# A change to a kernel

A Trainium2 kernel in raw Bass. Each change is traced through the code before it is run; then its result is given, and at the end why.

## The inputs

From the reference program:

~~~python
D_MODEL = 1024
BATCH = 1
SEQ = 256
DEPTH = 2
N_MIXERS = 3
D_PLE = 256
NORM_EPS = 1e-6
Q_BLOCK = 128
NEG_INF = -1e30
MLA_HEADS = 16
MLA_Q_RANK = 384
MLA_KV_RANK = 256
MLA_NOPE = 64
MLA_ROPE = 32
MLA_V = 64
ROPE_THETA = 10000.0
DIL_PATTERNS = ((128, 1), (512, 4), (2048, 16))
DIL_GROUPS = len(DIL_PATTERNS)
DIL_HEADS = 16
DIL_HEAD_DIM = 64
REL_BUCKETS = 32
REL_MAX_DIST = 2048
FOX_HEADS = 16
FOX_HEAD_DIM = 64
D_FF = -(-8 * D_MODEL // (3 * 256)) * 256
HEAD_DIM = 64
N_MIX_HEADS = D_MODEL // HEAD_DIM
CONV_WIDTH = D_MODEL // 4
CONV_GROUPS = CONV_WIDTH // HEAD_DIM
RET_HEADS = (N_MIX_HEADS - CONV_GROUPS) // 2
MOBA_HEADS = N_MIX_HEADS - CONV_GROUPS - RET_HEADS
RET_WIDTH = RET_HEADS * HEAD_DIM
MOBA_WIDTH = MOBA_HEADS * HEAD_DIM
IN_COLS = 4 * RET_WIDTH + 3 * MOBA_WIDTH + 3 * CONV_WIDTH
CONV_K = 3
RET_CHUNK = 128
MOBA_BLOCK = 256
MOBA_TOPK = 3
MOBA_Q_CHUNK = 16
REL_MAX_DIST_2 = 128
ROPE_BASE = 10000.0
DN_ALPHA = (2.0 * DEPTH) ** 0.25
def setup_inputs(seed=0):
    out = dict(first_inputs(seed))
    for name, value in second_inputs(seed + 1).items():
        if name != "x":
            out[name + "_2"] = value
    return out
def setup_inputs(seed=0):
    import zlib
    import numpy as np
    out = dict(_drawn_inputs(seed))
    spreads = {}
    factors = {'rel_bias_2': 4.709}
    for name, (base, spread) in spreads.items():
        noise = np.random.default_rng([zlib.crc32(name.encode()), seed]).standard_normal(out[name].shape)
        drawn = base * np.exp(spread * noise) if base else spread * noise
        out[name] = jnp.asarray(drawn.astype(out[name].dtype))
    for name, factor in factors.items():
        out[name] = (out[name] * factor).astype(out[name].dtype)
    return out
~~~

## The kernel

This version passes the check below. Parts that the changes do not touch are left out, as marked.

~~~python
from contextlib import ExitStack, contextmanager
import math
import numpy as np
import concourse.bass as bass
from concourse import mybir
F32 = mybir.dt.float32
F32R = mybir.dt.float32r
I32 = mybir.dt.int32
BF16 = mybir.dt.bfloat16
ALU = mybir.AluOpType
ACT = mybir.ActivationFunctionType
AX = mybir.AxisListType
P = 128
SEQ = 256
TB = SEQ // P
# ... lines 16 to 24 left out
HOLD = 3
LANES = 3
MLA_Q, MLA_KV, NOPE, ROPE, MLA_V = 384, 256, 64, 32, 64
MLA_A = MLA_Q + MLA_KV + ROPE
MLA_HD = NOPE + ROPE
MLA_GROUP = 4
MLA_STEPS = 16 // MLA_GROUP
DIL = ((128, 1), (512, 4), (2048, 16))
NG = len(DIL)
PAIRS = 8
HD = 64
RH = 6
RW = RH * HD
BUCKETS = 32
CAUSAL_W = P + 2 * P
SPAN = 3 * P
NEG = -1e30
RMS_EPS, LN_EPS = 1e-6, 1e-5
ALPHA = 4.0 ** 0.25
MLA_WIDTHS = (3 * MLA_GROUP * MLA_HD, 2 * MLA_GROUP * NOPE, 2 * MLA_GROUP * MLA_V)
DIL_WIDTHS = (W, W, W, 3 * 384, 3 * 384, 2 * 384)
PROJ_N, FFN_OUT_N = KT // 2, FT // 2
TAIL1 = PROJ_N + FT + FFN_OUT_N + PROJ_N + 1
TAIL2 = PROJ_N + FT + FFN_OUT_N
MIX2_WIDTHS = (W,) * 9 + (3 * 384, 3 * 384, 2 * 384) + (W,) * 3
STAGES = (
    ("w_mla_a", 1, (W, W, W)),
    ("w_mla_heads", MLA_STEPS, MLA_WIDTHS),
    ("w_tail0", TAIL1 // GROUP, (W,) * GROUP),
    ("w_dil", PAIRS, DIL_WIDTHS),
    ("w_tail1", TAIL1 // GROUP, (W,) * GROUP),
    ("w_mix2", 1, MIX2_WIDTHS),
    ("w_tail2", TAIL2 // GROUP, (W,) * GROUP), ("w_tail2b", 1, (W,) * (TAIL2 % GROUP)),
    ("w_mix3", 1, MIX2_WIDTHS),
    ("w_tail3", TAIL2 // GROUP, (W,) * GROUP), ("w_tail3b", 1, (W,) * (TAIL2 % GROUP)),
)
CHUNKS = sum(n * len(ws) for _, n, ws in STAGES)
C_MLA_A = 0
PIECES = tuple((0, kt * BANK, BANK, kt) for kt in range(4)) + tuple((1, kt * BANK, BANK, kt) for kt in range(4)) + (
    (2, 0, 4 * (MLA_A - BANK), 0), (2, 4 * (MLA_A - BANK), 4 * (MLA_A - BANK), 4))
C_MLA = 3
C_ROWS = C_MLA + 3 + SLOTS
K_FIRST_AT = 1
WARM = 12
C_TAIL0 = C_MLA + MLA_STEPS * 3
C_DIL = C_TAIL0 + TAIL1
C_TAIL1 = C_DIL + PAIRS * 6
C_L2 = C_TAIL1 + TAIL1
C_L3 = C_L2 + len(MIX2_WIDTHS) + TAIL2
FIRST = (C_TAIL0, C_TAIL1, C_L2 + len(MIX2_WIDTHS), C_L3 + len(MIX2_WIDTHS))
C_WO = FIRST
C_IN = tuple(c + PROJ_N for c in FIRST)
C_OUT = tuple(c + FT for c in C_IN)
C_GATE = tuple(c + FFN_OUT_N for c in C_OUT[:2])
C_PROJ = tuple(c + PROJ_N for c in C_GATE)
C_MIX = (C_MLA_A, C_DIL, C_L2, C_L3)
TURN_TILES = (0, 5, 8, 8, 8, 8, 8, 8, 3, 8, 8, 3, 8)
(T_MLA, T_MLA_C, T_FFN0, T_PLE0, T_DIL, T_FFN1, T_PLE1,
 T_MIX2, T_RET2, T_FFN2, T_MIX3, T_RET3, T_FFN3) = range(len(TURN_TILES))
T_FFN = (T_FFN0, T_FFN1, T_FFN2, T_FFN3)
C_PARTS = (range(0, 1), range(1, 3), range(3, 5))
# ... lines 86 to 92 stand in the diff
Y_AT = {("wo", 0): (3, 5), ("wo", 1): (0, 3), ("out", 0): (0, 4), ("out", 1): (0, 4), ("out", 2): (0, 4), ("out", 3): (0, 4)}
PAIRS_AT = ((4, 5), (6, 7), (2, 3))
ROWS_AT = {T_FFN0: ((3, 4), (5, 6)), T_DIL: ((4,), (6,)), T_FFN1: ((0, 1), (3, 6)),
           T_FFN2: ((6, 7), (0, 1)), T_FFN3: ((6, 7), (0, 1))}
TURNED_AT = {t: (1, 3) if t == T_DIL else (2, 3, 0, 1) for t in ROWS_AT}
TWOS = {t: len(at[0]) for t, at in ROWS_AT.items()}
TWOS_BEFORE = {t: sum(TWOS[u] for u in ROWS_AT if u < t) for t in ROWS_AT}
BEGUN = {t: 2 * n for t, n in TWOS.items()}
BEGUN_BEFORE = {t: 2 * n for t, n in TWOS_BEFORE.items()}
D_NEAR, D_FAR = (1, 5), (3, 6)
D_TILE = (0, 1, 0)
PAIRED = tuple(FT - BEGUN[t] for t in T_FFN)
FIRST_OF = {T_FFN0: C_IN[0], T_DIL: C_DIL, T_FFN1: C_IN[1], T_FFN2: C_IN[2], T_FFN3: C_IN[3]}
R_AT = {T_FFN0: 7, T_DIL: 5, T_FFN1: 7}
BIAS_AT = ((7, 0), (7, 32), (7, 64), (7, 96))
GAINED = (T_MLA, T_MLA_C, T_FFN0, T_DIL, T_FFN1)
YS = (("wo", 0), ("out", 0), ("proj", 0), ("wo", 1), ("out", 1), ("proj", 1), ("wo", 2), ("out", 2), ("wo", 3), ("out", 3))
LN_YS = YS[6:]
def turn_at(t):
    return TURN_AT.get(t, (4, 5, 6, 7))
def turn_parts(t, tb):
    for k in range(TURN_HALVES[t]):
        b = tb * TURN_HALVES[t] + k
        yield b, turn_at(t)[b], C_PARTS[k] if t == T_MLA_C else range(4 * k, min(4 * k + 4, TURN_TILES[t]))
def y_at(name, l):
    return Y_AT.get((name, l), (0, 2))
def y_chunk(name, l):
    return {"wo": lambda: C_WO[l] + PROJ_N, "out": lambda: C_OUT[l] + FFN_OUT_N, "proj": lambda: C_PROJ[l] + 1}[name]() - 1
def rows_before(t):
    return 2 * TB * sum(u not in (T_RET2, T_RET3) for u in range(T_FFN0, t))
def rows_of(t, tb, half):
    return rows_before(t) + 2 * tb + half + 1
def build(nc, x, xT, pT, positions, inv_freq, gain_fm, gain_rows, onehot, rel_table, rel_table_2, causal, decay,
          ret_cos, ret_sin, ffn_conv, mix_conv, identity, weights, out):
    heads_all = NG * 16 + RH
    bias_rows = nc.dram_tensor("bias_rows", [heads_all, SPAN], F32, kind="Internal").ap()
    bias_tiles = nc.dram_tensor("bias_tiles", [heads_all, P, 2 * P], F32, kind="Internal").ap()
    ctx = ExitStack()
    with ctx:
        def sb(name, shape, dt=F32, at=ctx):
            return at.enter_context(nc.sbuf_tensor(name, shape, dt))
        def sem(name):
            return ctx.enter_context(nc.semaphore(name))
        with ExitStack() as part:
            raw = sb("raw", [P, SLOTS, W], F32, part)
        w_lo = sb("w_lo", [P, SLOTS, W], F32R)
        w_hi = sb("w_hi", [P, SLOTS, W], F32R)
        h = sb("h", [P, TB, D])
        t1 = sb("t1", [P, TB, D])
        xt_both = sb("xt_both", [P, 2, KT, SEQ], F32R)
        xt_hi, xt_lo = xt_both[:, 0], xt_both[:, 1]
        ot_hi = sb("ot_hi", [P, KT, SEQ], F32R)
        ot_lo = sb("ot_lo", [P, KT, SEQ], F32R)
        p_raw = sb("p_raw", [P, 2, 2, SEQ])
        gbuf = sb("gbuf", [P, 2, D])
        ident = sb("ident", [P, P])
        mask = sb("mask", [P, CAUSAL_W])
        gains = sb("gains", [P, len(GAINED), KT])
        fconv = sb("fconv", [P, 2, FT, 3])
        mconv = sb("mconv", [P, 2, 2, 3])
        rcos = sb("rcos", [P, TB, HD // 2])
# ... lines 154 to 156 left out
        inv_f = sb("inv_f", [P, ROPE // 2])
        cos_p = sb("cos_p", [P, TB, ROPE // 2])
        sin_p = sb("sin_p", [P, TB, ROPE // 2])
# ... lines 160 to 180 left out
        with ExitStack() as part:
            oneh = sb("oneh", [BUCKETS + 1, NG + 1, SPAN], F32, part)
            brow = sb("brow", [96 + RH, NG + 1, SPAN], F32, part)
            ang = sb("ang", [P, 3, TB, ROPE // 2], F32, part)
            a_rows = sb("a_rows", [P, TB, MLA_A], F32, part)
            k_rot = sb("k_rot", [P, TB, ROPE], F32, part)
            rtmp = sb("rtmp", [P, 4, TB, MLA_GROUP, ROPE // 2], F32, part)
# ... lines 188 to 219 left out
        psum = ctx.enter_context(nc.psum_tensor("psum", [P, 8, BANK], F32))
# ... lines 221 to 229 left out
        def table_of(tab, turns, t, kt):
            return tab[:, turns.index(t), kt:kt + 1]
# ... lines 232 to 255 left out
        bias_src_in = sem("bias_src_in")
# ... lines 257 to 286 left out
        ang_ready = sem("ang_ready")
# ... lines 288 to 346 left out
        dve_step = sem("dve_step")
# ... lines 348 to 350 left out
        def _(sp):
# ... lines 352 to 376 left out
            sp.dma_start(oneh[:, :, :], onehot).then_inc(bias_src_in, 16)
            sp.wait_ge(table_set, 1)
            sp.dma_start(table[0:BUCKETS, 0:NG * 16], rel_table).then_inc(bias_src_in, 16)
            sp.dma_start(table[0:BUCKETS, NG * 16:], rel_table_2).then_inc(bias_src_in, 16)
# ... lines 381 to 447 left out
        def _(pe):
# ... lines 449 to 465 left out
            def arrive(t, tb, kt):
                if t == T_MLA_C and kt in (0, 1):
                    pe.wait_ge(xt_ready, BANKS_BEFORE[t] + tb * TURN_HALVES[t] + kt + 1)
                elif t not in (None, T_MLA_C) and kt % 4 == 0:
# ... lines 470 to 489 left out
            def begin_tiles(t, c, then):
                twos = TWOS[t]
                def part(k, views, tb, midway=lambda: None):
                    tok = slice(tb * P, (tb + 1) * P)
                    bank = ROWS_AT[t][tb][k]
                    for half, (hi, lo) in enumerate(views):
                        for j in range(KT // 2):
                            kt = half * KT // 2 + j
                            arrive(t, tb, kt)
                            ins = split_x(psum[:, bank, :], xt_hi[:, kt, tok], xt_lo[:, kt, tok],
# ... lines 500 to 527 left out
            def tiles_product(c, bank):
                hi, lo = chunk(c, 2 * P)
                for half in range(2):
                    f = slice(half * P, (half + 1) * P)
                    for kt in range(KT):
                        ins = split_w(psum[:, bank, half * SEQ:(half + 1) * SEQ], hi[:, kt, f], lo[:, kt, f],
                                      xt_hi[:, kt, :], xt_lo[:, kt, :], kt == 0, kt == KT - 1)
                ins.then_inc(chunk_used, 1)
            def paired_product(c, banks, second=lambda: None):
# ... lines 537 to 544 left out
                for f, both in parts:
                    for kt in range(KT):
                        mm(both[:, 0], lo[:, kt, f], xt_hi[:, kt, :], False, False)
# ... lines 548 to 623 left out
            xt = (xt_hi, xt_lo)
            def ffn(l):
# ... lines 626 to 641 left out
                    wide_chunk(C_OUT[l], m, FFN_OUT_N, (ht_hi, ht_lo), y_at("out", l),
                               second=(lambda: pe.wait_ge(hidden_ready, l * FT + FT - 2)) if m == 0 else lambda: None)
                pe.wait_ge(hidden_ready, l * FT + FT)
                wide_end(C_OUT[l], FFN_OUT_N, (ht_hi, ht_lo), y_at("out", l), (T_PLE0, T_PLE1, T_MIX3, None)[l], l >= 2)
            ot = (ot_hi, ot_lo)
            def wo(l, m):
                wide_chunk(C_WO[l], m, PROJ_N, ot, y_at("wo", l), l >= 2)
            def wo_part(l, m):
                hi, lo = chunk(C_WO[l] + m, D)
                return lambda tb, midway=None: wide_block(tb, m, hi, lo, PROJ_N, ot, y_at("wo", l), False, midway)
            def ple(l, t, then):
                gate_at, proj_at = (0, 2), (4, 6)
                def gate_part(m, hi, lo, tb):
                    arrive(t, tb, 0)
                    arrive(t, tb, 4)
                    return wide_block(tb, m, hi, lo, PROJ_N, xt, gate_at)
                begin(t, range(C_GATE[l], C_GATE[l] + 3), D, gate_part)
                gate3 = chunk(C_GATE[l] + 3, D)
                wide_block(0, 3, *gate3, PROJ_N, xt, gate_at).then_inc(gate0_ready, 1)
                pe.wait_ge(p_ready, l + 1)
                proj = chunk(C_PROJ[l], D)
                wide_block(0, 0, *proj, 1, ot, proj_at).then_inc(y0_ready, 1)
                wide_block(1, 3, *gate3, PROJ_N, xt, gate_at).then_inc(chunk_used, 1)
                turn_block(then, 0)
                wide_block(1, 0, *proj, 1, ot, proj_at).then_inc(chunk_used, 1)
            def a_first(kt):
                pe.wait_ge(x_lo_ready, kt + 1)
                pe.wait_ge(piece_hi, kt + 1)
                c, at, n, _ = PIECES[kt]
                cols, start, stop = slice(at, at + n), kt == 0, kt == KT - 1
                hi, lo = w_hi[:, c, cols], w_lo[:, c, cols]
                for tb in range(TB):
                    tok = slice(tb * P, (tb + 1) * P)
                    mm(psum[:, 2 * tb, :], xt_hi[:, kt, tok], hi, start, False)
                    mm(psum[:, 2 * tb, :], xt_lo[:, kt, tok], hi, False, False)
                pe.wait_ge(piece_lo, kt + 1)
                for tb in range(TB):
                    ins = mm(psum[:, 2 * tb, :], xt_hi[:, kt, tb * P:(tb + 1) * P], lo, False, stop)
                if kt % 4 == 3:
                    ins.then_inc(chunk_used, 1)
            def a_rest():
                n = MLA_A - BANK
                hi, lo = chunk(2, n)
                for tb in range(TB):
                    tok = slice(tb * P, (tb + 1) * P)
                    for kt in range(KT):
                        if tb == 0 and kt % 4 == 0:
                            pe.wait_ge(piece_lo, KT + kt // 4 + 1)
                        ins = split_x(psum[:, 2 * tb + 1, 0:n], xt_hi[:, kt, tok], xt_lo[:, kt, tok], hi[:, kt, :], lo[:, kt, :],
                                      kt == 0, kt == KT - 1)
                    if tb == 0:
                        ins.then_inc(a0_ready, 1)
                ins.then_inc(chunk_used, 1)
            pe.wait_ge(warm_set, 1)
            for _ in range(WARM):
                mm(psum[:, 3, :], warm[:, 0:P], warm, True, True)
            for kt in range(KT):
                a_first(kt)
            a_rest()
            pe.wait_ge(ident_in, 16)
            def bias(g):
                n, (bank, at) = 16 if g < NG else RH, BIAS_AT[g]
# ... lines 704 to 711 stand in the diff
                rows_product(c, gq, range(3), xt, [psum[:, 3, 0:gq], psum[:, 4, 0:gq]], True, True, t)
                if t is not None:
                    pe.wait_ge(xt_ready, BANKS_BEFORE[t] + TURN_BANKS[t])
                kv = (xt_hi[:, 3:5, :], xt_lo[:, 3:5, :])
                rows_product(c + 1, gk, range(2), kv, [psum[:, 5, 0:gk], psum[:, 5, gk:2 * gk]], True, True)
                rows_product(c + 2, gk, range(2), kv, [psum[:, 6, 0:gk], psum[:, 6, gk:2 * gk]], True, True)
            def turn_heads(rows, at):
                for hh in range(MLA_GROUP):
                    for tb in range(TB):
                        bank, off = at + hh // 2, (hh % 2) * SEQ + tb * P
                        ins = nc.tensor.transpose(psum[0:MLA_HD, bank, off:off + P], rows[:, tb, hh, :], ident[:, :])
                return ins
            def mla_turn_first():
                pe.wait_ge(k_roped, 1)
                pe.wait_ge(k_copied, 1)
                turn_heads(k_rows, K_FIRST_AT).then_inc(k_turned, 1)
                pe.wait_ge(roped, 1)
                turn_heads(q_rows, 3).then_inc(q_turned, 1)
                pe.wait_ge(heads_copied, 1)
            def mla_turn(step):
                pe.wait_ge(roped, step + 1)
                turn_heads(q_rows, 3).then_inc(q_turned, 1)
                pe.wait_ge(heads_copied, step + 1)
                turn_heads(k_rows, 5).then_inc(k_turned, 1)
            def mla_scores(step, first=False):
                if not first:
                    pe.wait_ge(over_ready, step)
                pe.wait_ge(q_ready, step + 1)
                pe.wait_ge(k_ready, step + 1)
                for hh in range(MLA_GROUP):
                    ins = mm(psum[:, 0, hh * P:(hh + 1) * P], qT[:, hh, 0:P], kT[:, hh, 0:P], True, True)
                ins.then_inc(scored, 1)
                for hh in range(MLA_GROUP):
                    ins = mm(flat[:, BANK + hh * SEQ:BANK + (hh + 1) * SEQ], qT[:, hh, P:SEQ], kT[:, hh, :], True, True)
                ins.then_inc(scored, 1)
            def spread(bank, off, qb, head0):
                for hh in range(2):
                    rows = slice(64 * hh, 64 * hh + 64)
                    inverse = rinv_q[:, qb, head0 + hh:head0 + hh + 1]
                    ins = mm(psum[rows, bank, off:off + P], inverse.to_broadcast([P, HD]), ident[:, :], True, True)
                return ins
            def mla_probs(step):
                pe.wait_ge(exped, 2 * step + 2)
                for j in range(3 * MLA_GROUP):
                    ins = nc.tensor.transpose(flat[:, j * P:(j + 1) * P], prob0[:, j * P:(j + 1) * P], ident[:, :])
                ins.then_inc(p_turned, 1)
            def mla_sum(step, bank_free):
                pe.wait_ge(pt_ready, step + 1)
                pe.wait_ge(sums_inverted, step + 1)
                for j in range(MLA_GROUP // 2):
                    for qb in range(2):
                        ins = spread(0, j * SEQ + qb * P, qb, 2 * j)
                ins.then_inc(sums_spread, 1)
                pe.wait_ge(heads_copied, step + 1)
                bank_free()
                for hh in range(MLA_GROUP):
                    rows = slice(64 * (hh % 2), 64 * (hh % 2) + 64)
                    off = (hh // 2) * SEQ
                    far = MLA_GROUP + 2 * hh
                    mm(psum[rows, 7, off:off + P], v_rows[:, step % 2, 0, hh, :], probT0[:, hh, :], True, True)
                    mm(psum[rows, 7, off + P:off + SEQ], v_rows[:, step % 2, 0, hh, :], probT0[:, far, :], True, False)
                    ins = mm(psum[rows, 7, off + P:off + SEQ], v_rows[:, step % 2, 1, hh, :], probT0[:, far + 1, :], False, True)
# ... lines 774 to 781 stand in the diff
            mla_probs(0)
            mla_turn(1)
            mla_sum(0, lambda: pe.wait_ge(brow_out, NG + 1))
            for step in range(1, MLA_STEPS - 1):
                mla_scores(step)
                mla_gemm(step + 1)
                mla_probs(step)
                mla_turn(step + 1)
                mla_sum(step, lambda: pe.wait_ge(ot_ready, step))
            last = MLA_STEPS - 1
            mla_scores(last)
            pe.wait_ge(ot_ready, 1)
            wo(0, 0)
            pe.wait_ge(ot_ready, 2)
            wo1 = wo_part(0, 1)
            wo1(0, lambda: mla_probs(last))
            mla_sum(last, lambda: None)
            pe.wait_ge(ot_ready, 3)
            wo2 = wo_part(0, 2)
            wo2(0)
            pe.wait_ge(ot_ready, last + 1)
            wo3 = wo_part(0, 3)
            wo3(0).then_inc(y0_ready, 1)
            wo1(1).then_inc(chunk_used, 1)
            wo2(1).then_inc(chunk_used, 1)
            turn_block(T_FFN0, 0)
            wo3(1).then_inc(chunk_used, 1)
            ffn(0)
            ple(0, T_PLE0, T_DIL)
            def d_tiles(u, pair, turn_last=None):
                if u == 1 and pair > 0:
                    pe.wait_ge(d_maxed, 4 * pair - 2)
                if u == 2 and pair > 0:
                    pe.wait_ge(dqk_copied, NG * pair + 1)
                elif pair > 0:
                    pe.wait_ge(dqk_copied, NG * pair)
                def second():
                    if u == 0 and pair > 1:
                        pe.wait_ge(d_ready, pair - 1)
                    if turn_last is not None:
                        turn_last()
                paired_product(C_DIL + 6 * pair + u, (D_TILE[u], D_TILE[u] + 2), second)
            def d_values(n, pair):
                if n == 0 and pair > 0:
                    pe.wait_ge(d_maxed, 4 * pair - 2)
                    pe.wait_ge(dqk_copied, NG * pair + 2)
                elif n == 0:
                    pe.wait_ge(dqk_copied, BEGUN[T_DIL])
                kts = (range(0, 3), range(3, 6), range(6, 8))[n]
                rows_product(C_DIL + 6 * pair + 3 + n, 3 * P, kts, xt, [psum[:, 3, 0:3 * P], psum[:, 4, 0:3 * P]],
                             n == 0, n == 2)
            def d_near(hh, g):
                return psum[:, D_NEAR[hh], g * P:(g + 1) * P]
            def d_far(hh, g):
                at = D_FAR[hh] * BANK + g * SEQ
                return flat[:, at:at + SEQ]
            def d_scores(pair, par):
                pe.wait_ge(dqk_copied, NG * (pair + 1))
                if pair > 0:
                    pe.wait_ge(d_pt, 2 * pair)
                qk = [dqk[64 * hh:64 * hh + 64, par] for hh in range(2)]
                for g in range(NG):
# ... lines 844 to 889 left out
            def then(turn_last):
                turn_r(2, T_DIL)
                d_tiles(2, 0, turn_last)
            begin_tiles(T_DIL, C_DIL, then)
# ... lines 894 to 915 left out
            turn_block(T_FFN1, 0)
# ... lines 917 to 919 left out
            for l in (2, 3):
# ... lines 921 to 925 left out
                def mix_part(k, hi, lo, tb):
# ... lines 927 to 929 left out
                    for j in range(4):
                        kt = 4 * half + j
                        ins = split_x(mix_bank(b, tb), xt_hi[:, kt, tok], xt_lo[:, kt, tok], hi[:, j, :], lo[:, j, :],
# ... lines 933 to 1014 left out
        def _(act):
# ... lines 1016 to 1025 left out
            def turn_hi_block(t, dst, tb):
                tok = slice(tb * P, (tb + 1) * P)
                for b, at, kts in turn_parts(t, tb):
                    act.wait_ge(turned, BANKS_BEFORE[t] + b + 1)
                    for n, kt in enumerate(kts):
                        src = psum[:, at, n * P:(n + 1) * P]
                        if t in GAINED:
                            ins = nc.scalar.activation(dst[:, kt, tok], src, ACT.Copy, scale=table_of(gains, GAINED, t, kt))
                    if t not in GAINED:
                        ins = nc.scalar.activation(dst[:, kts.start:kts.stop, tok],
                                                   psum[:, at, 0:len(kts) * P].rearrange("p (k t) -> p k t", t=P), ACT.Copy)
                    ins.then_inc(turned_hi, 1)
# ... lines 1038 to 1050 left out
            def border(t, y, c, normed):
                twos = TWOS.get(t, 0)
                for tb in range(TB):
# ... lines 1054 to 1058 left out
                    turn_hi_block(t, xt_hi, tb)
# ... lines 1060 to 1076 left out
            def ffn(l):
# ... lines 1078 to 1094 left out
                if l < 2:
                    act.wait_ge(p_in, 16)
                    nc.scalar.activation(ot_hi[:, 0:2, :], p_raw[:, l], ACT.Copy).then_inc(p_hi_ready, 1)
                else:
                    load_norm(2 * (l - 2) + 1)
                for m in range(1, FFN_OUT_N - 1):
                    ahead(C_OUT[l] + m, LEAD)
                last = C_OUT[l] + FFN_OUT_N - 1
                if l < 2:
                    border((T_PLE0, T_PLE1)[l], ("out", l), last, False)
                elif l == 2:
                    border(T_MIX3, None, last, False)
            def load_norm(count):
                act.wait_ge(rows_ready, rows_of((T_FFN2, T_MIX3, T_FFN3)[count - 1], TB - 1, 1))
                for slot in range(2):
                    load_gain(4 + 2 * count + slot, slot)
            def ple(l, then):
                for m in range(PROJ_N - 1):
                    ahead(C_GATE[l] + m, LEAD)
                for tb in range(TB):
                    if tb == 0:
                        act.wait_ge(gate0_ready, l + 1)
                    else:
                        ahead(C_GATE[l] + PROJ_N - 1, LEAD)
                        act.wait_ge(chunk_used, C_PROJ[l])
                    nc.scalar.activation(t1[:, tb, :], flat[:, 2 * tb * BANK:(2 * tb + 2) * BANK],
                                         ACT.Sigmoid).then_inc(sig_ready, 1)
                border(then, None, C_PROJ[l], then == T_DIL)
            pieces = [0]
            def hi_piece(count=1):
                for k in range(pieces[0], pieces[0] + count):
                    c, at, n, _ = PIECES[k]
                    act.wait_ge(piece_in[k], 16)
                    nc.scalar.activation(w_hi[:, c, at:at + n], raw[:, c, at:at + n], ACT.Copy).then_inc(piece_hi, 1)
                pieces[0] += count
            act.wait_ge(warm_set, 1)
            nc.scalar.activation(preset[:, 4:5], warm[:, 0:1].bitcast(F32), ACT.Copy)
            act.wait_ge(gains_in, 16)
            for kt in range(KT):
                if kt % 2 == 0:
                    act.wait_ge(xT_in[kt // 2], 16)
                nc.scalar.activation(xt_hi[:, kt, :], x_cols[:, kt, :], ACT.Copy,
                                     scale=table_of(gains, GAINED, T_MLA, kt)).then_inc(x_hi_ready, 1)
                hi_piece()
            hi_piece(2)
            for tb in range(TB):
                act.wait_ge(x_in[tb], 16)
                h_squares(tb)
            ahead(C_MLA)
            load_gain(0, 0)
            load_gain(1, 1)
            ahead(C_MLA, 2)
            def a_squares(tb):
                nc.scalar.activation(unused[tb][:, 0:MLA_Q], a_rows[:, tb, 0:MLA_Q], ACT.Square, scale=MLA_Q ** -0.5,
                                     accum_out=stat[:, tb:tb + 1])
                nc.scalar.activation(unused[tb][:, MLA_Q:MLA_Q + MLA_KV], a_rows[:, tb, MLA_Q:MLA_Q + MLA_KV],
                                     ACT.Square, scale=MLA_KV ** -0.5,
                                     accum_out=stat[:, TB + tb:TB + tb + 1]).then_inc(squared, 1)
            act.wait_ge(a0_ready, 1)
            nc.scalar.activation(a_rows[:, 0, :], flat[:, 0:MLA_A], ACT.Copy).then_inc(a0_copied, 1)
            act.wait_ge(ang_ready, 1)
            nc.scalar.activation(sin_p[:, :, :], ang[:, 0], ACT.Sin)
# ... lines 1157 to 1166 stand in the diff
                nc.scalar.activation(brow[at:at + n, g, :], psum[at:at + n, bank, 0:SPAN], ACT.Copy).then_inc(brow_out, 1)
            gq, gk = MLA_GROUP * MLA_HD, MLA_GROUP * NOPE
            def mla_heads(at):
                c = C_MLA + 3 * at
                if at == 0:
                    ahead(c)
                    act.wait_ge(ra_ready, 1)
                elif at == 1:
                    mla_exp(0, 0)
                    ahead(c, 3)
                else:
                    ahead(c, 3)
                    mla_exp(at - 1, 0)
                act.wait_ge(chunk_used, c + 1)
                for tb in range(TB):
                    ins = nc.scalar.activation(q_rows[:, tb, :, :].rearrange("p h d -> p (h d)"), psum[:, 3 + tb, 0:gq],
                                               ACT.Copy, scale=rstd[:, 4 + tb:5 + tb])
                ins.then_inc(q_copied, 1)
                if at > 0:
                    mla_exp(at - 1, 1)
                act.wait_ge(chunk_used, c + 2)
                for tb in range(TB):
                    ins = nc.scalar.activation(k_rows[:, tb, :, 0:NOPE],
                                               psum[:, 5, tb * gk:(tb + 1) * gk].rearrange("p (h d) -> p h d", d=NOPE), ACT.Copy,
                                               scale=rstd[:, 6 + tb:7 + tb])
                if at == 0:
                    ins.then_inc(k_copied, 1)
                act.wait_ge(chunk_used, c + 3)
                if at > 1:
                    act.wait_ge(o_summed, at - 1)
                for tb in range(TB):
                    ins = nc.scalar.activation(v_rows[:, at % 2, tb, :, :].rearrange("p h d -> p (h d)"),
                                               psum[:, 6, tb * gk:(tb + 1) * gk], ACT.Copy, scale=rstd[:, 6 + tb:7 + tb])
                ins.then_inc(heads_copied, 1)
                if at == 0:
                    ahead(c + 1)
            def mla_qT(step):
                act.wait_ge(q_turned, step + 1)
                nc.scalar.activation(qT[:, :, :].rearrange("p h t -> p (h t)"), flat[0:MLA_HD, 3 * BANK:5 * BANK],
                                     ACT.Copy).then_inc(q_ready, 1)
            def mla_exp(step, qb):
                act.wait_ge(maxed, 2 * step + qb + 1)
                for hh in range(MLA_GROUP):
                    part = (slice(hh * P, (hh + 1) * P) if qb == 0
                            else slice(MLA_GROUP * P + hh * SEQ, MLA_GROUP * P + (hh + 1) * SEQ))
                    m = qb * MLA_GROUP + hh
                    ins = nc.scalar.activation(prob0[:, part], prob0[:, part], ACT.Exp, bias=nmax[:, m:m + 1],
                                               accum_out=rsum_q[:, qb, hh:hh + 1])
                ins.then_inc(exped, 1)
            def mla_pT(step):
                act.wait_ge(p_turned, step + 1)
                nc.scalar.activation(probT0[:, :, :].rearrange("p j q -> p (j q)"), flat[:, 0:3 * BANK],
                                     ACT.Copy).then_inc(pt_ready, 1)
            def mla_out(step):
                act.wait_ge(o_scaled, step + 1)
                nc.scalar.activation(ot_hi[:, bass.ds(2 * step, 2), :].rearrange("p j t -> p (j t)"), psum[:, 7, :],
                                     ACT.Copy).then_inc(o_hi, 1)
            mla_heads(0)
            mla_qT(0)
            for g in range(NG + 1):
                bias_copy(g)
            ahead(C_MLA + 2)
# ... lines 1229 to 1254 left out
            border(T_FFN0, ("wo", 0), C_WO[0] + 3, True)
            load_gain(2, 0)
            ffn(0)
            ple(0, T_DIL)
# ... lines 1259 to 1276 left out
            def d_exp(pair, hh):
                for qb, part in enumerate((slice(0, 3 * P), slice(3 * P, 9 * P))):
                    act.wait_ge(d_maxed, 4 * pair + 2 * hh + qb + 1)
                    col = 2 * hh + qb
                    nc.scalar.activation(prob1[:, hh, part], prob1[:, hh, part], ACT.Exp, bias=nmax[:, col:col + 1],
# ... lines 1282 to 1341 left out
            border(T_FFN1, ("wo", 1), C_WO[1] + 3, True)
# ... lines 1343 to 1346 left out
            for l in (2, 3):
# ... lines 1348 to 1384 left out
                for m in range(2 * RH):
                    part = sc2[:, m % RH, near if m < RH else far]
                    ins = nc.scalar.activation(part, part, ACT.Exp, bias=nmax[:, m:m + 1], accum_out=rsum[:, m:m + 1])
# ... lines 1388 to 1404 left out
                for tb in range(TB):
                    turn_hi_block((T_RET2, T_RET3)[n], ot_hi, tb)
# ... lines 1407 to 1411 left out
        def _(dve):
# ... lines 1413 to 1471 left out
            def add_rms_y(y, slot, load, t):
                dve.wait_ge(g_in[slot], 16 * load)
                for tb in range(TB):
# ... lines 1475 to 1492 left out
                    turn_lo_block(t, xt_hi, xt_lo, tb)
# ... lines 1494 to 1556 left out
                if l < 2:
                    dve.wait_ge(p_in, 16)
                    dve.wait_ge(p_hi_ready, l + 1)
                    v.tensor_tensor(ot_lo[:, 0:2, :], p_raw[:, l], ot_hi[:, 0:2, :].bitcast(F32), ALU.subtract).then_inc(p_ready, 1)
            def ple(l, then):
                for tb in range(TB):
                    dve.wait_ge(sig_ready, TB * l + tb + 1)
                    y_ready(("proj", l), tb)
                    rows = flat[:, (4 + 2 * tb) * BANK:(6 + 2 * tb) * BANK]
                    for half in range(2):
                        cols = slice(half * BANK, (half + 1) * BANK)
                        step(v.tensor_tensor(rows[:, cols], rows[:, cols], t1[:, tb, cols], ALU.mult))
                        v.tensor_tensor(h[:, tb, cols], rows[:, cols], h[:, tb, cols], ALU.add).then_inc(rows_ready, 1)
                    turn_lo_block(then, xt_hi, xt_lo, tb)
            def layer_norm(y, load, t=None):
                for tb in range(TB):
                    rows = y_rows(y, tb)
                    for half in range(2):
                        if half == 0:
                            dve.wait_ge(y_half_ready, TB * LN_YS.index(y) + tb + 1)
                        else:
                            y_ready(y, tb)
                        cols = slice(half * BANK, (half + 1) * BANK)
                        step(v.scalar_tensor_tensor(rows[:, cols], h[:, tb, cols], ALPHA, rows[:, cols], ALU.mult, ALU.add))
                        ins = v.bn_stats(bn6[:, tb, half, :], rows[:, cols])
                    step(ins)
                    step(v.bn_aggr(mv[:, tb, :], bn6[:, tb, :, :]))
                    if tb == 0:
                        for slot in range(2):
                            dve.wait_ge(g_in[slot], 16 * load)
                    rounds = [of_col(tb)]
                    step(v.tensor_scalar(rounds[0][0], mv[:, tb, 1:2], LN_EPS, None, ALU.add))
                    rsqrt_begin(rounds)
                    step(v.scalar_tensor_tensor(rows, rows, mv[:, tb, 0:1], gbuf[:, 0, :], ALU.subtract, ALU.mult))
                    step(rsqrt_end(rounds))
                    for half in range(2):
                        cols = slice(half * BANK, (half + 1) * BANK)
                        v.scalar_tensor_tensor(h[:, tb, cols], rows[:, cols], rstd[:, tb:tb + 1], gbuf[:, 1, cols],
                                               ALU.mult, ALU.add).then_inc(rows_ready, 1)
                    if t is not None:
                        turn_lo_block(t, xt_hi, xt_lo, tb)
            def rotate(x1, x2, cos, sin, tmp):
                v.tensor_tensor(tmp[0], x1, cos, ALU.mult)
                v.tensor_tensor(tmp[1], x2, sin, ALU.mult)
                v.tensor_tensor(tmp[2], x2, cos, ALU.mult)
                step(v.tensor_tensor(tmp[3], x1, sin, ALU.mult))
                v.tensor_tensor(x1, tmp[0], tmp[1], ALU.subtract)
                return v.tensor_tensor(x2, tmp[2], tmp[3], ALU.add)
            v.memset(warm.bitcast(F32), 0.0).then_inc(warm_set, 1)
            v.memset(table[:, :], 1.0).then_inc(table_set, 1)
            dve.wait_ge(gains_in, 16)
            for kt in range(KT):
                if kt % 2 == 0:
                    dve.wait_ge(xT_in[kt // 2], 16)
                full = psum[:, 4 + kt % 4, kt // 4 * SEQ:kt // 4 * SEQ + SEQ]
                step(v.tensor_scalar(full, x_cols[:, kt, :], table_of(gains, GAINED, T_MLA, kt), None, ALU.mult))
                dve.wait_ge(x_hi_ready, kt + 1)
                v.tensor_tensor(xt_lo[:, kt, :], full, xt_hi[:, kt, :].bitcast(F32), ALU.subtract).then_inc(x_lo_ready, 1)
            dve.wait_ge(ang_in, 32)
            two_pi = 2 * math.pi
            c1 = 6.28125
            c2 = float(np.float32(np.round((two_pi - c1) * 2 ** 20) / 2 ** 20))
            c3 = float(np.float32(two_pi - c1 - c2))
            rounder = 1.5 * 2 ** 23
            turns, kept, size = [psum[:, 4, k * TB * ROPE // 2:(k + 1) * TB * ROPE // 2].rearrange("p (b f) -> p b f", b=TB)
                                 for k in range(3)]
            step(v.tensor_copy(pos_f[:, :], pos_i[:, :]))
            for tb in range(TB):
                step(v.tensor_scalar(ang[:, 0, tb, :], inv_f[:, :], pos_f[:, tb:tb + 1], None, ALU.mult))
            step(v.tensor_scalar(turns, ang[:, 0], 1 / two_pi, rounder, ALU.mult, ALU.add))
            step(v.tensor_scalar(turns, turns, rounder, None, ALU.subtract))
            for part in (c1, c2, c3):
                step(v.scalar_tensor_tensor(ang[:, 0], turns, -part, ang[:, 0], ALU.mult, ALU.add))
            step(v.tensor_scalar(kept, ang[:, 0], 3.1415925, -3.1415925, ALU.min, ALU.max))
            v.tensor_scalar(ang[:, 0], kept, 1.0, None, ALU.mult)
            step(v.tensor_scalar(ang[:, 2], kept, -1.0, None, ALU.mult))
            step(v.tensor_tensor(size, kept, ang[:, 2], ALU.max))
            v.tensor_scalar(ang[:, 1], size, -1.0, math.pi / 2, ALU.mult, ALU.add).then_inc(ang_ready, 1)
            e_r, r_r, half_r, w_r = [k[:, 8:8 + TB] for k in (var, rstd, nhalf, newton)]
            dve.wait_ge(h_squared, TB)
            step(v.tensor_scalar(e_r, stat[:, 2 * TB:3 * TB], RMS_EPS, None, ALU.add))
            step(rsqrt_begin([(e_r, r_r, half_r, w_r)]))
            for n in range(3):
                step(v.tensor_tensor(w_r, r_r, r_r, ALU.mult))
                step(v.tensor_tensor(w_r, w_r, half_r, ALU.mult))
                ins = v.scalar_tensor_tensor(r_r, w_r, 1.5, r_r, ALU.add, ALU.mult)
                if n < 2:
                    step(ins)
            ins.then_inc(r0_ready, 1)
            dve.wait_ge(chunk_used, 3)
            v.tensor_copy(a_rows[:, 1, :], flat[:, 2 * BANK:2 * BANK + MLA_A]).then_inc(a1_copied, 1)
            turn_lo(T_MLA_C, xt_hi, xt_lo)
            squares[0] = 2
            dve.wait_ge(r0_ready, 1)
            dve.wait_ge(a0_copied, 1)
            dve.wait_ge(a1_copied, 1)
            dve.wait_ge(sincos, 1)
            half = ROPE // 2
            for tb in range(TB):
                ins = v.tensor_scalar(k_rot[:, tb, :], a_rows[:, tb, MLA_Q + MLA_KV:], rstd[:, 8 + tb:9 + tb], None, ALU.mult)
            step(ins)
            step(rotate(k_rot[:, :, 0:half], k_rot[:, :, half:], cos_p[:, :, :], sin_p[:, :, :],
                        [rtmp[:, k, :, 0, :] for k in range(4)]))
            v.tensor_copy(k_rows[:, :, :, NOPE:], k_rot[:, :, :].unsqueeze(2).to_broadcast([P, TB, MLA_GROUP, ROPE])).then_inc(k_roped, 1)
            near4, far4 = slice(0, MLA_GROUP * P), slice(MLA_GROUP * P, MLA_GROUP * CAUSAL_W)
            def mla_rope(at):
                heads = [P, TB, MLA_GROUP, half]
                dve.wait_ge(q_copied, at + 1)
                rotate(q_rows[:, :, :, NOPE:NOPE + half], q_rows[:, :, :, NOPE + half:],
                       cos_p[:, :, :].unsqueeze(2).to_broadcast(heads), sin_p[:, :, :].unsqueeze(2).to_broadcast(heads),
                       [rtmp[:, k] for k in range(4)]).then_inc(roped, 1)
            def mla_kT(at, bank=5):
                dve.wait_ge(k_turned, at + 1)
                v.tensor_copy(kT[:, :, :].rearrange("p h t -> p (h t)"),
                              flat[0:MLA_HD, bank * BANK:(bank + 2) * BANK]).then_inc(k_ready, 1)
            def mla_softmax(at):
                parts = ((near4, psum[:, 0, :], mask[:, 0:P], P), (far4, flat[:, BANK:3 * BANK], mask[:, P:], SEQ))
                of = lambda tile, qb: tile[:, qb * MLA_GROUP:(qb + 1) * MLA_GROUP]
                dve.wait_ge(mask_in, 16)
                for qb, (part, src, msk, k) in enumerate(parts):
                    dve.wait_ge(scored, 2 * at + qb + 1)
                    step(v.scalar_tensor_tensor(by_head(prob0[:, part], k), by_head(src, k), MLA_HD ** -0.5,
                                                msk.unsqueeze(1).to_broadcast([P, MLA_GROUP, k]), ALU.mult, ALU.add))
                    v.tensor_reduce(of(nmax, qb), by_head(prob0[:, part], k), AX.X, ALU.max, negate=True).then_inc(maxed, 1)
            def mla_invert(at):
                dve.wait_ge(exped, 2 * at + 2)
                v.reciprocal(rinv_q[:, :, :], rsum_q[:, :, :]).then_inc(sums_inverted, 1)
            def mla_out(at):
                dve.wait_ge(sums_spread, at + 1)
# ... lines 1686 to 1707 left out
            add_rms_y(("wo", 0), 0, 1, T_FFN0)
            rms_r()
            r_rows(rb_ffn, 1, T_FFN0)
            ffn(0)
            add_rms_y(("out", 0), 1, 1, T_PLE0)
            ple(0, T_DIL)
            rms_r()
            r_rows(rb_dil, 2, T_DIL)
            def d_qk(u, par, pair, begun=False):
                if begun:
                    dve.wait_ge(rows_turned, BEGUN_BEFORE[T_DIL] + u + 1)
                    v.tensor_tensor(dqk[:, par, u], psum[:, TURNED_AT[T_DIL][u], :].rearrange("p (a t) -> p a t", a=2),
                                    rb_dil[:, :].unsqueeze(1).to_broadcast([P, 2, SEQ]), ALU.mult).then_inc(dqk_copied, 1)
                else:
                    halves = [psum[:, D_TILE[u] + 2 * half, 0:SEQ] for half in range(2)]
                    dve.wait_ge(d_rest_ready, 2 * (NG * pair + u - BEGUN[T_DIL] + 1))
# ... lines 1724 to 1732 left out
            def d_step(pair, par, loads, begun=True, ahead=True):
# ... lines 1734 to 1737 left out
                for hh in range(2):
                    bias = dbias[:, par, hh, :]
# ... lines 1740 to 1742 left out
                    for qb, (part, src) in enumerate(parts):
# ... lines 1744 to 1747 left out
                        step(v.scalar_tensor_tensor(out, src, HD ** -0.5, bias[:, part], ALU.mult, ALU.add))
# ... lines 1749 to 1758 left out
            for u in range(NG):
                d_qk(u, 0, 0, u < BEGUN[T_DIL])
# ... lines 1761 to 1766 left out
            add_rms_y(("wo", 1), 0, 2, T_FFN1)
            rms_r()
            r_rows(rb_ffn, 3, T_FFN1)
# ... lines 1770 to 1773 left out
            for l in (2, 3):
                n = l - 2
                c = C_MIX[l]
                for part in range(2):
# ... lines 1778 to 1780 left out
                    size = TB * RH * HD // 2
                    tmp = [t1[:, :, :].rearrange("p b f -> p (b f)")[:, k * size:(k + 1) * size]
# ... lines 1783 to 1876 left out
def constants():
# ... lines 1878 to 1887 left out
    inv_mla = (np.float32(10000.0) ** (-np.arange(ROPE // 2, dtype=np.float32) / np.float32(ROPE // 2))).astype(np.float32)
    return {
        "causal": causal, "decay": decay, "ret_cos": rows(np.cos(ang)), "ret_sin": rows(np.sin(ang)),
        "inv_freq": np.ascontiguousarray(np.broadcast_to(inv_mla, (P, ROPE // 2))),
# ... lines 1892 to 1913 left out
def pack(a):
# ... lines 1915 to 1931 left out
    for i in range(PAIRS):
        at = lambda g, kind: (3 * g + kind) * D + i * P
        vcols = np.concatenate([np.arange(at(g, 2), at(g, 2) + P) for g in range(NG)])
        tiles = begun(wd, TWOS[T_DIL] if i == 0 else 0, NG, at(0, 0), at(0, 1), 3 * D)
# ... lines 1936 to 1948 left out
def kernel(**inputs):
# ... lines 1950 to 1956 left out
    by_turn = {T_MLA: feat(norm_g[0, 0]), T_MLA_C: c_gain, T_FFN0: feat(norm_g[0, 2]),
               T_DIL: feat(norm_g[1, 0]), T_FFN1: feat(norm_g[1, 2])}
# ... lines 1959 to 1981 left out
~~~

## The check

Each version is built for the chip and then run in the instruction-level simulator with its race detector on. The run must end, and the outputs must be finite and agree with the reference within bounds. A version can fail by a data race, a semaphore race, a deadlock, NaN or inf, wrong values, a read of memory that it has not written, or a refusal by the build. The simulator fills memory that was never written with NaN and refuses most reads of bytes that still belong to an earlier tile. The race detector takes semaphore waits and drains, with what follows from them, as order. Queue order serves between TensorE's matmuls and transposes, except in the row-tile case below; on another engine it does not order a compute instruction's write after an earlier compute instruction's read, whatever the distance. It also counts as data races, when nothing orders them, two engines on one PSUM bank and 32-partition quadrant, reads included; two matmuls from different row tiles of one tiling mode into one bank and quadrant; and two Pool instructions in which different Q7 cores both read or both write the same 16 partitions, the cores being counted from each operand's start partition. A wait on an engine's compute instruction covers its earlier compute instructions. Most reads of SBUF or PSUM bytes last written under another tensor's name are refused, padding included.

## Change 1, to the kernel above

~~~diff
--- before.py
+++ after.py
@@ -86,7 +86,7 @@
 TURN_HALVES = tuple(len(C_PARTS) if t == T_MLA_C else (n + 3) // 4 for t, n in enumerate(TURN_TILES))
 TURN_BANKS = tuple(TB * n for n in TURN_HALVES)
 BANKS_BEFORE = tuple(sum(TURN_BANKS[:t]) for t in range(len(TURN_TILES)))
-TURN_AT = {T_MLA_C: (0, 1, 7, 2, 5, 6), T_PLE0: (2, 3, 6, 7), T_FFN0: (7, 0, 1, 2), T_DIL: (0, 1, 2, 3), T_FFN1: (5, 6, 7, 2),
+TURN_AT = {T_MLA_C: (0, 1, 4, 2, 5, 6), T_PLE0: (2, 3, 6, 7), T_FFN0: (7, 0, 1, 2), T_DIL: (0, 1, 2, 3), T_FFN1: (5, 6, 7, 2),
            T_PLE1: (2, 3, 6, 7), T_MIX3: (2, 3, 6, 7), T_MIX2: (0, 1, 2, 3),
            T_FFN2: (4, 5, 2, 3), T_FFN3: (4, 5, 2, 3),
            T_RET2: (6, 7), T_RET3: (6, 7)}
@@ -704,8 +704,11 @@
                 mm(psum[at:at + n, bank, 0:SPAN], table[:, 16 * g:16 * g + n], oneh[:, g, :], True, True).then_inc(bias_made, 1)
             pe.wait_ge(a0_copied, 1)
             turn_tiles(T_MLA_C, 0, a_rows)
+            pe.wait_ge(bias_src_in, 48)
+            bias(0)
             pe.wait_ge(a1_copied, 1)
             turn_tiles(T_MLA_C, 1, a_rows)
+            bias(1)
             gq, gk = MLA_GROUP * MLA_HD, MLA_GROUP * NOPE
             def mla_gemm(at, t=None):
                 c = C_MLA + 3 * at
@@ -774,8 +777,7 @@
                 ins.then_inc(o_summed, 1)
             mla_gemm(0, T_MLA_C)
             mla_turn_first()
-            pe.wait_ge(bias_src_in, 48)
-            for g in range(NG + 1):
+            for g in range(2, NG + 1):
                 bias(g)
             mla_scores(0, True)
             mla_gemm(1)
@@ -1157,10 +1159,10 @@
             nc.scalar.activation(cos_p[:, :, :], ang[:, 1], ACT.Sin).then_inc(sincos, 1)
             act.wait_ge(a0_copied, 1)
             a_squares(0)
-            turn_hi_block(T_MLA_C, xt_hi, 0)
             act.wait_ge(a1_copied, 1)
             a_squares(1)
-            turn_hi_block(T_MLA_C, xt_hi, 1)
+            for tb in range(TB):
+                turn_hi_block(T_MLA_C, xt_hi, tb)
             def bias_copy(g):
                 n, (bank, at) = 16 if g < NG else RH, BIAS_AT[g]
                 act.wait_ge(bias_made, g + 1)
~~~

### Trace

1. The diff, hunk by hunk.
   - `TURN_AT[T_MLA_C]`: the third bank goes from 7 to 4.
   - PE, before the gemm: `wait_ge(bias_src_in, 48)` and `bias(0)` go between the two `turn_tiles`, and `bias(1)` after them. They write bank 7, partitions 0 and 32 up, and increment `bias_made`.
   - PE, after `mla_turn_first`: the wait is gone and the loop runs over g = 2, 3.
   - ACT: `turn_hi_block(T_MLA_C, xt_hi, 0)` moves behind `wait_ge(a1_copied, 1)` and `a_squares(1)`.

2. Turn banks. `TURN_HALVES[T_MLA_C]` is 3 and `b = tb * 3 + k`. Block 0 uses banks 0, 1, 4 for tiles 0, 1-2, 3-4. Block 1 uses banks 2, 5, 6. Bank 4 is therefore written by PE in `turn_tiles(T_MLA_C, 0, a_rows)`, whose nearest printed preceding waits are `ident_in` and `a0_copied`.

3. Who used bank 4 before? In DVE's first loop `full = psum[:, 4 + kt % 4, ...]` takes bank 4 at kt 0 and 4. Both end in `x_lo_ready` increments 1 and 5, and `a_first(7)` waits for 8. This use closes. The next use is `turns, kept, size = [psum[:, 4, k * TB * ROPE // 2:...]`. With TB = 2 and ROPE // 2 = 16 these are columns 0:32, 32:64 and 64:96 of bank 4, on all partitions. DVE writes and reads them from the first `turns` instruction through the read of `size` that increments `ang_ready`.

4. Does PE know of `ang_ready` before it writes bank 4? The chain is `a_rest` tb 0, `a0_ready`, then ACT's copy of `flat[:, 0:MLA_A]` with `.then_inc(a0_copied, 1)`. Only after that increment does ACT execute `act.wait_ge(ang_ready, 1)`. So `a0_copied` carries nothing about the angles. DVE's angle work comes after its eighth `x_lo_ready`, and also behind `dve.wait_ge(ang_in, 32)`. `x_lo_ready` = 8 does not cover it either. `a1_copied` would cover it, since DVE issues it later in the same stream, but PE waits for it only after block 0 has been turned.

5. Could `piece_lo` or `chunk_used` bring the order? No increment of `piece_lo` is in the printed DVE sequence from the x loop to `ang_ready`; its producer is left out. `chunk_used` for these chunks comes from PE. The added `bias_src_in` wait stands after the bank 4 writes, and its DMAs wait on `table_set`, an early DVE memset. The interior of `turn_tiles` is left out as well. Under the old table its block 0 wrote 0, 1 and 7, for which the printed semaphores suffice: bank 7 was last read at kt = 7. On the printed lines nothing orders the angle accesses against the transposes of tiles 3 and 4. The Trainium skill's PSUM page says TensorE and VectorE on one bank and quadrant collide even at different columns.

6. Bank 4 afterwards. In `mla_gemm(0)`, products go to banks 3 and 4. Does the tb 1 product overwrite bank 4 before its readers finish? `arrive(t, 1, 0)` waits for `xt_ready` of base + 3 + 0 + 1 = base + 4. Block 0's third bank is base + 3, and its lo subtraction needs ACT's hi part. That edge closes.

7. Bias in bank 7. Its last earlier reader is DVE at kt 7, covered by `x_lo_ready` = 8. The two outputs lie in quadrants 0 and 1. The DMA total 3 x 16 = 48 precedes `bias(0)`, so table and one-hot data have landed. `bias(2)` and `bias(3)` go to partitions 64 and 96 while ACT may copy quadrants 0 and 1; different quadrants do not collide. `bias_made` still rises 1, 2, 3, 4 in order for `bias_copy`, and `mla_sum(0)` waits for `brow_out` of 4 before it writes bank 7.

8. Can ACT's new order form a cycle? `a1_copied` needs `chunk_used` = 3 from `a_rest` and the prior angle work. PE's `a_rest` needs nothing of `turned_hi`. DVE does the a1 copy before `turn_lo`, so ACT proceeds to both turn blocks. No cycle appears. The memory behind `unused[tb]` is left out.

9. Weighing. Moving the bias products and the squares closes. Bank 4 in block 0 is the fault: PE writes it with no path from DVE's range reduction, so the missing order exists on every schedule, even if timing separates them. Corruption of the angles could follow, but the detector should object first. The forecast is a PSUM data race on bank 4.

Verdict before the run: it fails with a data race (chance of passing: 7 in 100).

### Result

The version failed with a data race.

~~~text
PsumBankConflict: PSUM bank conflict (core 0): PE WRITE(psum) and the earlier DVE READ(psum) both use PSUM bank 4, partitions 0-31, and nothing orders them: the earlier instruction is DVE instruction #31 and engine PE is only synchronized with DVE instructions through #18.
Prior Instruction I-11333 : DVE TensorScalarPtr wait:S[dve_step]>=19 out=[dt.float32@ang_set+32:[[96, 128], [1, 32]]] in=[dt.float32@psum_set+2112:[[4096, 128], [1, 32]], -1, 1.5707963267948966] op0=AluOpType.mult reverse0=False op1=AluOpType.add reverse1=False apply_transpose=False is_tensor_scalar_addr=False is_scalar_tensor_tensor=False is_tensor_tensor_scan=False negate_second_output=False  update:S[ang_ready]++1
Current Instruction I-1282 :  PE Matmult out=[dt.float32@psum_set+2048:[[4096, 128], [1, 128]]] in=[dt.float32@ident_set:[[128, 128], [1, 128]], dt.float32@a_rows_set+384:[[1344, 128], [1, 128]]] start_tensor_calc=True stop_tensor_calc=True is_transpose=True tile_size=(128, 128) tile_position=(0, 0) 
Prior Instruction Traceback:
  File
~~~

## Trying a fix

Steps 3 to 5 found it. PE's write at psum_set+2048, from a_rows_set+384, is tile 3; DVE #31 reads `size` at +2112, and x_lo_ready = 8 covers only #18. PE needs `ang_ready` before block 0; the wait keeps both bias products early.

~~~diff
--- before.py
+++ after.py
@@ -704,4 +704,5 @@
                 mm(psum[at:at + n, bank, 0:SPAN], table[:, 16 * g:16 * g + n], oneh[:, g, :], True, True).then_inc(bias_made, 1)
             pe.wait_ge(a0_copied, 1)
+            pe.wait_ge(ang_ready, 1)
             turn_tiles(T_MLA_C, 0, a_rows)
             pe.wait_ge(bias_src_in, 48)
~~~

The increment of `ang_ready` sits on DVE #31, the last access to the bank 4 scratch, so the wait orders every angle access before tiles 3 and 4. DVE reaches it without any PE result printed after `a_first`, so no cycle appears. The semaphore rises once. What remains is a second fault in left-out lines: the interior of `turn_tiles`, the memory behind `unused[tb]`, or SP's waits ahead of the bias DMAs. Passing is likely. Chance of passing: 88 in 100.

The patched version passed the check.

The run confirms that `pe.wait_ge(ang_ready, 1)` orders the pair for the checker; the patched version was not run on a chip. The patch cures the fault but adds more order than needed: tiles 0 to 2, in banks 0 and 1, now wait for the angle work too. `bias(0)` follows tiles 3 and 4 in PE's queue, so it waits with them wherever the wait stands ahead of those tiles. Moving `turns, kept, size` to bank 5, which block 1 turns into after `a1_copied`, is another place to mend; it was not run.

## Why change 1 failed

The deciding rule is in the message and the Trainium skill's PSUM page: two engines on one bank and quadrant need an order. Before the change, block 0 avoided bank 4; PE's next use of it, the tb 1 product of `mla_gemm(0, T_MLA_C)`, comes after `pe.wait_ge(a1_copied, 1)`, and DVE signals `a1_copied` after the angle work. The results on a chip can be wrong if the accesses overlap: that page records collisions with wrong data. Overlap on a chip: not run.

The trace in hindsight. Step 4 decided it, and it holds, as do step 3's columns for `size`. Step 5 has one slip: of the three `bias_src_in` DMAs, the one for `oneh` is issued before `sp.wait_ge(table_set, 1)`, so only the two table loads wait on `table_set`; the wait for 48 still covers all three. Steps 5 and 8 leaned on left-out code: the producer of `piece_lo`, the body of `turn_tiles` and `unused[tb]`. The message settles that no hidden wait in `turn_tiles` or behind `piece_lo` orders the pair. The pass of the patched version bears out, for the checker only, steps 7 and 8 on the moved bias products and ACT's order.

To carry over. When a turn or product moves to another PSUM bank, list every use of that bank and its quadrants on other engines, scratch included. For each earlier use, check that a chain of waits leads from it to the new write; a semaphore signalled merely near it does not serve. Later uses need a chain from the new write in the same way.
